# A change to a kernel

A Trainium2 kernel in raw Bass for eight cores. Each change is traced through the code before it is run; then its result is given, and at the end why.

## The inputs

From the reference program:

~~~python
D_MODEL = 1024
BATCH = 8
SEQ = 4096
DEPTH = 1
D_FF = 2816
D_A = D_MODEL
D_B = D_MODEL
GROUP = 128
CONV_A = 31
CONV_B = 3
EPS = 1e-6
SPLITS = (D_A, 2 * D_A, 2 * D_A + D_B, 2 * D_A + 2 * D_B, 2 * D_A + 3 * D_B, 2 * D_A + 3 * D_B + D_MODEL)
D_IN = 2 * D_A + 3 * D_B + 2 * D_MODEL
kernel_name = "macaron_gated_conformer_shortconv_hybrid"
def setup_inputs(seed: int = 0) -> dict:
    key = jax.random.key(seed)
    ks = jax.random.split(key, 24)
    f32 = jnp.float32
    def nrm(k, shape, fan_in):
        return jax.random.normal(k, shape, f32) * (fan_in ** -0.5)
    def gain(k, shape):
        return 1.0 + 0.01 * jax.random.normal(k, shape, f32)
    L = DEPTH
    return {
        "x": jax.random.normal(ks[0], (BATCH, SEQ, D_MODEL), f32),
        "ffn1_norm": gain(ks[1], (L, D_MODEL)),
        "ffn1_w_gate": nrm(ks[2], (L, D_MODEL, D_FF), D_MODEL),
        "ffn1_w_up": nrm(ks[3], (L, D_MODEL, D_FF), D_MODEL),
        "ffn1_w_down": nrm(ks[4], (L, D_FF, D_MODEL), D_FF),
        "mix_norm": gain(ks[5], (L, D_MODEL)),
        "w_in": nrm(ks[6], (L, D_MODEL, D_IN), D_MODEL),
        "a_dw_w": nrm(ks[7], (L, CONV_A, D_A), CONV_A),
        "a_dw_b": 0.01 * jax.random.normal(ks[8], (L, D_A), f32),
        "a_ln_g": gain(ks[9], (L, D_A)),
        "a_ln_b": 0.01 * jax.random.normal(ks[10], (L, D_A), f32),
        "a_w_out": nrm(ks[11], (L, D_A, D_MODEL), D_A),
        "b_conv_w": nrm(ks[12], (L, CONV_B, D_B), CONV_B),
        "b_w_out": nrm(ks[13], (L, D_B, D_MODEL), D_B),
        "w_o": nrm(ks[14], (L, D_MODEL, D_MODEL), D_MODEL),
        "ffn2_norm": gain(ks[15], (L, D_MODEL)),
        "ffn2_w_gate": nrm(ks[16], (L, D_MODEL, D_FF), D_MODEL),
        "ffn2_w_up": nrm(ks[17], (L, D_MODEL, D_FF), D_MODEL),
        "ffn2_w_down": nrm(ks[18], (L, D_FF, D_MODEL), D_FF),
        "final_norm": gain(ks[19], (D_MODEL,)),
    }
~~~

## The kernel

This version passes the check below. Parts that the changes do not touch are left out, as marked.

~~~python
import numpy as np
import concourse.bass as bass
import concourse.mybir as mybir
from contextlib import ExitStack
from concourse.bass_utils import run_bass_kernel_spmd
F32 = mybir.dt.float32
BF16 = mybir.dt.bfloat16
ALU = mybir.AluOpType
AF = mybir.ActivationFunctionType
N_CORES = 8
D = 1024
KC = 8
SEQ = 4096
W = 1024
NB = W // 512
NT = SEQ // W
FF = 2816
FC = FF // 128
DN = 11
CA = 31
CB = 3
HA = CA - 1
HB = CB - 1
EPS = 1e-6
V_FFN1, V_MIX, V_FFN2, V_FINAL = 0, 8, 16, 24
V_ADWB, V_ALNG, V_ALNB, V_ADW = 32, 40, 48, 56
V_BCW = V_ADW + 8 * CA
NV = V_BCW + 8 * CB
RING = 6 // NB
NSLOT = 6
NFP = 5
NSTG = 8
NSQ = 2
NABUF = 2
# ... lines 35 to 40 stand in the diff
RESIDENT = [u for u in UNITS if u[:2] in ((0, 1), (NT - 1, 2))]
HALVED = [u[0] for n, ph in enumerate(PHASES) for u in ph[:1] if u[:2] == (n - 1, 2)]
def span(a):
    if isinstance(a, tuple) and len(a) == 3:
        return a[2] * 512, a[2] * 512 + 512
    return 0, W
def tile(a):
    return a[0] if isinstance(a, tuple) else a
def merged_key(t, e):
    return (t, 0, e) if t in HALVED else t
def parts(t, which):
    return [u for u in UNITS if u[:2] == (t, which)]
# ... lines 53 to 60 left out
    kind, i = pid_key
    if kind in ("gu1", "dn1"):
# ... lines 63 to 84 left out
    for (kind, i), n in PID.items():
        out[n] = np.concatenate(seqs[kind][16 * i:16 * i + 16], axis=1)
    return out
def pack_vecs(inp):
    v = np.zeros((128, NV), np.float32)
    def col(a):
        return np.asarray(a, np.float32).reshape(8, 128).T
# ... lines 92 to 101 left out
    v[:, V_BCW:V_BCW + 8 * CB] = bcw.reshape(CB, 8, 128).transpose(2, 1, 0).reshape(128, 8 * CB)
    return v
MM = 216.0 * NB
SLACK = 400.0
COST_PE = {"f": 16 * MM, "d": 22 * MM, "head": 16 * MM, "tail": 24 * MM, "g": 16 * MM, "m": 16 * MM, "o": 8 * MM,
# ... lines 107 to 113 stand in the diff
    pe = [0.0]
    dve = [0.0]
    taps = []
# ... lines 117 to 122 stand in the diff
    def put(kind, a, b=0):
        order.append((kind, a, b))
# ... lines 125 to 135 stand in the diff
            tap()
    def head():
        if heads and len(taps) <= 12:
            t, j = heads[0]
            if ready["um"] >= t and (t == 0 or ready["ln"] >= 8 * (t - 1) + j):
                heads.pop(0)
                fill(pe[0] + COST_PE["head"])
                put("head", t, j)
                taps.extend((t, j, k) for k in range(1, CA))
    def flush():
        while late and late[0][0] <= 0:
            put(*late.pop(0)[1])
    def main(kind, a, b):
        fill(pe[0] + cost(COST_PE, kind, a))
        put(kind, a, b)
        for x in late:
            x[0] -= 1
        flush()
        head()
        pe[0] = max(pe[0], dve[0] - (RING - 1) * 8 * MM)
    def unit(u, nxt, same, um_for, fin_for, merged):
# ... lines 157 to 163 stand in the diff
                late.append([2, ("os", merged, f + 1)])
                if f == 6:
# ... lines 166 to 171 stand in the diff
                if f == 5:
                    ready["um"] = 0
# ... lines 174 to 188 stand in the diff
                put("um", um_for, d - 1)
        if u == LAST:
            for x in late:
                x[0] = 0
            flush()
# ... lines 194 to 214 stand in the diff
                norm["l2"] = True
            elif norm["la"] == KC:
                put("lp", t, 0)
                put("lp", t, 1)
# ... lines 219 to 244 stand in the diff
        if t not in HALVED:
            for i in range(2):
                put("u", nxt, i)
            main("m", t, KC - 1)
# ... lines 249 to 254 left out
        else:
            main("m", t, KC - 1)
            for e in (0, 1):
                a = merged_key(t, e)
                for i in range(KC):
                    main("o", a, i)
                    late.append([2, ("os", a, i)])
                    if i == KC - 1:
                        late.append([2, ("ro", a, 0)])
# ... lines 264 to 274 stand in the diff
        if p == 0:
            heads.extend((0, j) for j in range(KC))
        for n, u in enumerate(ph):
            same = n + 1 < len(ph)
            nxt = UNITS[UNITS.index(u) + 1] if u != LAST else None
            um_for = p + 1 if not same and p + 1 < NT else None
            unit(u, nxt, same, um_for, fin_for, merged)
            merged = None
            fin_for = u if u[1] == 2 else None
        if p < NT:
            while heads and heads[0][0] == p:
                while len(taps) > 12:
                    tap()
                head()
            if p + 1 < NT:
                heads.extend((p + 1, j) for j in range(KC))
# ... lines 291 to 298 stand in the diff
        U_BUF[_u] = (_p + 1) % 2
class Tables:
    def __init__(self, sem):
        self.num = {}
# ... lines 303 to 306 left out
        num = self.num
        self.group = {}
        self.freed = []
        self.fp = {}
        self.fp_freed = []
        self.sq = {}
        self.stg = {}
        self.stg_list = []
        self.stg_prev = []
        entry, counts, owner = 0, [0] * NSTG, [None] * NSTG
        self.store = {}
# ... lines 318 to 320 left out
        for s in ORDER:
# ... lines 322 to 333 left out
            if fps:
                self.fp[s] = len(self.fp_freed)
                self.fp_freed += [(sem[k], v) for k, v in fps]
            if kind in ("xs", "ds", "os"):
                self.sq[s] = len(self.sq)
            if kind in ("rx", "rd", "ro"):
                self.root[s] = len(self.root) + 1
            if kind in ("xs", "ds", "os") and b == 0 or kind == "lp" and b == 0:
                self.stat[s] = len(self.stat_freed)
                if kind == "lp":
# ... lines 344 to 351 stand in the diff
                if entry % NSTG + wide > NSTG:
                    entry += 1
                e = entry % NSTG
                entry += wide
                counts[e] += 16
                self.stg[s] = (e, wide, counts[e])
                self.stg_list.append(s)
# ... lines 359 to 366 stand in the diff
        at = {}
        self.pos = {}
        for i, s in enumerate(ORDER):
            self.pos[s] = i
        for s in ORDER:
# ... lines 372 to 378 stand in the diff
                keys, own = [("tl", c) for c in range(24 * b // 16, (24 * b + 23) // 16 + 1)], (kind, a)
            elif kind in ("g", "m"):
                keys, own = [("gg" if kind == "g" else "yy", b)], (kind, a)
            elif kind == "o":
                keys, own = [("oo", b // 2)], (kind, a)
# ... lines 384 to 414 left out
        for key, n in self.slab.items():
            first.setdefault(n, self.pos[key[0]])
        for n in self.wb:
            self.back_at.setdefault(first[n], []).append(n)
# ... lines 419 to 427 stand in the diff
            return [("d", u, b) for u in parts(tile(a), 1)]
        if kind in ("u", "d") and a[1] == 2:
            return [("o", merged_key(a[0], e), b) for e in (a[2:] if a[0] in HALVED else (0,))]
        if kind == "fin":
# ... lines 432 to 438 stand in the diff
    nc = bass.Bass("TRN2", target_bir_lowering=False)
    xT = nc.dram_tensor("xT", [NT, KC, 128, W], F32, kind="ExternalInput").ap()
    wpack = nc.dram_tensor("wpack", [NSLAB, 128, SLABW], F32, kind="ExternalInput").ap()
    vecs_d = nc.dram_tensor("vecs", [128, NV], F32, kind="ExternalInput").ap()
    outT = nc.dram_tensor("outT", [NT, KC, 128, W], F32, kind="ExternalOutput").ap()
    wbf = nc.dram_tensor("wbf", [NSLAB, 128, SLABW], BF16).ap()
    hs = nc.dram_tensor("hs", [NT, KC, 128, W], F32).ap()
    with ExitStack() as st:
        def sb(name, shape, dt):
            return st.enter_context(nc.sbuf_tensor(name, shape, dt))
        ub = [sb("ub%d" % i, [128, KC, W], BF16) for i in range(2)]
        reg = sb("reg", [128, 24, W], BF16)
        acc = sb("acc", [128, KC, W], F32)
        abuf = [sb("abuf%d" % i, [128, HA + W], F32) for i in range(NABUF)]
        cxb = [sb("cx%d" % i, [128, HB + W], F32) for i in range(NCX)]
# ... lines 454 to 456 left out
        sq = [sb("sq%d" % i, [128, W], BF16) for i in range(NSQ)]
        fp = [sb("fp%d" % i, [128, W], F32) for i in range(NFP)]
        rsX = sb("rsX", [128, W], F32)
# ... lines 460 to 465 left out
        statp = [st.enter_context(nc.psum_tensor("pst%d" % i, [128, W], F32)) for i in range(2 // NB)]
        S = {k: st.enter_context(nc.semaphore("s_" + k)) for k in SEMS}
        s_load = [st.enter_context(nc.semaphore("s_load%d" % i)) for i in range(NSLOT)]
        s_cast = [st.enter_context(nc.semaphore("s_cast%d" % i)) for i in range(NSLOT)]
        s_stage = [st.enter_context(nc.semaphore("s_stage%d" % i)) for i in range(NSTG)]
# ... lines 471 to 477 stand in the diff
        act = [reg[:, f, :] for f in range(FC)]
        bact = [reg[:, j, :] for j in range(8)]
        aact = [reg[:, 8 + j, :] for j in range(8)]
        mm = [reg[:, 16 + j, :] for j in range(8)]
# ... lines 482 to 491 left out
        def staged(s):
            e, _, count = T.stg[s]
            return s_stage[e], count
        def chunk(s):
            e, wide, _ = T.stg[s]
            return stage[:, e * 512:(e + wide) * 512]
        def wblk(n, c):
# ... lines 499 to 509 stand in the diff
        def rs_for(s):
            kind, a, _ = s
            lo, hi = span(a)
            if kind == "um":
                return rsM[a % 2][:]
            if kind == "fin":
                return rs2[:, lo:hi]
            return (rsX if a[1] == 1 else rs2)[:, lo:hi]
        def root_for(s):
            kind, a, _ = s
            if kind == "um":
# ... lines 521 to 531 stand in the diff
        def roots_before(s):
            found = []
            for half in range(*span(s[1]), 512):
                prev = [o for o in ORDER[:T.pos[s]] if o[0] in ("rx", "rd", "ro") and span(o[1])[0] <= half < span(o[1])[1]
# ... lines 536 to 543 left out
        def tensor_program(pe):
            def block(out, lhs, rhs, first, last, a=None):
                lo, hi = span(a)
# ... lines 547 to 553 left out
            def warm(n):
                for _ in range(n):
                    pe.matmul(ring[RING - 1][:, 0:512], lhsT=ones[:], rhs=act[0][:, 0:512], start=True, stop=True)
            pe.wait_ge(S["ones"], 1)
            pe.wait_ge(S["zero"], 1)
            warm(8)
            for s in ORDER:
# ... lines 561 to 572 stand in the diff
                    else:
                        r = eight(ps(g), n, 0, u, a)
                    r.then_inc(S["gate"], 1)
                    if g + 1 >= RING:
                        pe.wait_ge(*T.freed[g + 1 - RING])
                    eight(ps(g + 1), n, 8, u, a).then_inc(S["up"], 1)
                elif kind == "d":
                    g = T.group[s]
                    pe.wait_ge(*T.freed[g - RING])
                    for f in range(FC):
# ... lines 583 to 588 left out
                        r = block(ps(g), wblk(n, c), act[f], f == 0, f == FC - 1, a)
                    r.then_inc(S["down"], 1)
                elif kind in ("xs", "ds", "os"):
                    if s in T.stat and T.stat[s]:
# ... lines 593 to 599 stand in the diff
                    u = [ub[a % 2][:, k, :] for k in range(KC)]
                    g = T.group[s]
                    pe.wait_ge(*landed(n))
                    if b == 0:
                        pe.wait_ge(S["um"], num["um", a, 7])
                    pe.wait_ge(*T.freed[g - RING])
                    eight(ps(g), n, 8, u).then_inc(S["ag"], 1)
                    pe.wait_ge(*T.freed[g + 1 - RING])
                    eight(ps(g + 1), n, 0, u).then_inc(S["av"], 1)
                elif kind == "tail":
                    u = [ub[a % 2][:, k, :] for k in range(KC)]
                    g = T.group[s]
                    for part, name in enumerate(("bxp", "bcp", "bb")):
                        pe.wait_ge(*T.freed[g + part - RING])
# ... lines 614 to 620 left out
                elif kind == "lp":
                    s0 = ("lp", a, 0)
                    g = T.group[s0]
                    if b == 0:
                        pe.wait_ge(*T.freed[g - RING])
                        pe.wait_ge(*T.stat_freed[T.stat[s] - 1])
                    for j in range(4 * b, 4 * b + 4):
                        pe.wait_ge(S["la"], 2 * num["la", a, j])
# ... lines 629 to 631 left out
                elif kind == "g":
# ... lines 633 to 636 left out
                    pe.wait_ge(*T.freed[g - RING])
                    eight(ps(g), n, 0, u).then_inc(S["ga"], 1)
                    pe.wait_ge(*T.freed[g + 1 - RING])
                    eight(ps(g + 1), n, 8, u).then_inc(S["gb"], 1)
                elif kind == "m":
# ... lines 642 to 644 left out
                    if b == 0:
                        pe.wait_ge(S["aact"], num["ln", a, 7])
                        pe.wait_ge(S["bact"], num["tail", a, 7])
                    pe.wait_ge(*T.freed[g - RING])
                    eight(ps(g), n, 0, aact).then_inc(S["ya"], 1)
                    pe.wait_ge(*T.freed[g + 1 - RING])
                    eight(ps(g + 1), n, 8, bact).then_inc(S["yb"], 1)
                elif kind == "o":
                    n = T.slab[s, ("oo", b // 2)]
                    g = T.group[s]
                    pe.wait_ge(*landed(n))
                    pe.wait_ge(*T.freed[g - RING])
                    for k in range(KC):
                        if b == 0 and (k == 0 or k > 5):
# ... lines 659 to 668 stand in the diff
                if kind in ("xs", "ds", "os"):
# ... lines 670 to 678 stand in the diff
                    elif kind == "ds":
                        d = ("d", a, b)
                        ac.wait_ge(S["h"], num[d])
                        src = acc[:, b, lo:hi] if a in RESIDENT else chunk(d)
                    else:
                        o = ("o", a, b)
                        ac.wait_ge(S["h2"], num[o])
                        src = acc[:, b, lo:hi] if tile(a) == NT - 1 else chunk(o)
# ... lines 687 to 692 stand in the diff
                    for p in roots_before(s):
                        ac.wait_ge(*scaled(p))
                    ac.wait_ge(S["stat"], T.sq[x, a, 7] + 1)
                    ac.activation(out=rs_of(s), in_=statp[0][:, lo:hi], func=AF.Sqrt, bias=EPS, scale=1.0).then_inc(S["root"], 1)
                elif kind == "f":
                    i = T.fp[s]
                    lo, hi = span(a)
                    if i >= NFP:
                        ac.wait_ge(*T.fp_freed[i - NFP])
                    ac.wait_ge(S["gate"], n)
                    ac.activation(out=fp[i % NFP][:, lo:hi], in_=ps(T.group[s])[:, lo:hi], func=AF.Silu).then_inc(S["silu"], 1)
                elif kind == "head":
                    i = T.fp[s]
                    buf = abuf[(n - 1) % NABUF]
                    ac.wait_ge(*T.fp_freed[i - NFP])
                    ac.wait_ge(S["ag"], n)
                    ac.activation(out=fp[i % NFP][:], in_=ps(T.group[s])[:], func=AF.Tanh, scale=0.5).then_inc(S["th"], 1)
                    if n > NABUF:
                        ac.wait_ge(S["tap"], HA * (n - NABUF))
# ... lines 712 to 716 left out
                    ac.activation(out=buf[:, 0:HA], in_=ahist[:, b, :], func=AF.Copy).then_inc(S["hin"], 1)
                    ac.wait_ge(S["glu"], n)
                    ac.wait_ge(S["hin"], n)
                    ac.activation(out=ahist[:, b, :], in_=buf[:, W:W + HA], func=AF.Copy).then_inc(S["hout"], 1)
                    if a == 0:
                        ac.wait_ge(S["half"], 1)
                        ac.wait_ge(S["um"], num["um", 0, 7])
                        ac.wait_ge(*stored(("d", (0, 1), b)))
                    else:
                        ac.wait_ge(S["aact"], num["ln", a - 1, b])
                    ac.activation(out=acc[:, b, :], in_=buf[:, 0:W], func=AF.Identity, scale=col(V_ADW + b * CA),
                                  bias=col(V_ADWB + b)).then_inc(S["tap0"], 1)
                elif kind == "tail":
                    i = T.fp[s]
                    buf = cxb[(n - 1) % NCX]
                    ac.wait_ge(*T.fp_freed[i - NFP])
                    ac.wait_ge(S["bxp"], n)
                    ac.activation(out=fp[i % NFP][:], in_=ps(T.group[s])[:], func=AF.Copy).then_inc(S["bx"], 1)
                    if n > NCX:
                        ac.wait_ge(S["bact"], n - NCX)
                    if a == 0:
                        ac.wait_ge(S["hist"], 2)
                    else:
                        ac.wait_ge(S["cout"], n - KC)
                    ac.activation(out=buf[:, 0:HB], in_=bhist[:, b, :], func=AF.Copy).then_inc(S["cin"], 1)
# ... lines 742 to 747 stand in the diff
                    ac.wait_ge(S["tap"], HA * num["head", a, b])
                    ac.activation(out=aact[b], in_=acc[:, b, :], func=AF.Square).then_inc(S["la"], 1)
                    ac.activation(out=mm[b], in_=acc[:, b, :], func=AF.Copy).then_inc(S["la"], 1)
                elif kind == "l1":
                    ac.wait_ge(S["lp"], 2 * n)
# ... lines 753 to 759 stand in the diff
                elif kind == "g":
                    i = T.fp[s]
                    ac.wait_ge(*T.fp_freed[i - NFP])
                    ac.wait_ge(S["ga"], n)
                    ac.activation(out=fp[i % NFP][:], in_=ps(T.group[s])[:], func=AF.Tanh, scale=0.5).then_inc(S["tha"], 1)
                    ac.wait_ge(*T.fp_freed[i + 1 - NFP])
                    ac.wait_ge(S["gb"], n)
                    ac.activation(out=fp[(i + 1) % NFP][:], in_=ps(T.group[s] + 1)[:], func=AF.Tanh, scale=0.5).then_inc(S["thb"], 1)
        def last_unit(t):
            return PHASES[t][-1]
        def vector_program(ve):
# ... lines 771 to 777 left out
            for s in ORDER:
                kind, a, b = s
                n = num[s]
                if kind == "f":
                    lo, hi = span(a)
# ... lines 783 to 788 left out
                    ve.tensor_tensor(out=act[b][:, lo:hi], in0=fp[T.fp[s] % NFP][:, lo:hi], in1=ps(T.group[s] + 1)[:, lo:hi],
                                     op=ALU.mult).then_inc(S["act"], 1)
                elif kind == "d":
                    lo, hi = span(a)
                    x = acc[:, b, lo:hi] if a in RESIDENT else chunk(s)
# ... lines 794 to 800 stand in the diff
                elif kind in ("rx", "rd", "ro"):
                    ve.wait_ge(S["root"], T.root[s])
                    ve.reciprocal(out=rs_of(s), in_=rs_of(s)).then_inc(S["rstd"], 1)
                elif kind in ("u", "um", "fin"):
                    ve.wait_ge(S["rstd"], T.root[root_for(s)])
                    if kind == "fin":
                        lo, hi = span(a)
                        if a not in RESIDENT:
                            ve.wait_ge(*staged(s))
                        src = acc[:, b, lo:hi] if a in RESIDENT else chunk(s)
                        out, gain = src, V_FINAL
                    elif kind == "um":
                        if b == 0 and a >= 2:
                            ve.wait_ge(S["gb"], num["g", a - 2, 7])
                        if b == 0:
                            ve.wait_ge(S["up"], num["f", um_after(a), FC - 1])
                        if a > 0:
                            ve.wait_ge(*staged(s))
                        out, gain = ub[a % 2][:, b, :], V_MIX
# ... lines 820 to 832 stand in the diff
                        else:
                            ve.wait_ge(*staged(s))
                            src = chunk(s)
                    ve.scalar_tensor_tensor(out=out, in0=src, scalar=col(gain + b), in1=rs_for(s), op0=ALU.mult,
                                            op1=ALU.mult).then_inc(S[kind], 1)
                elif kind == "head":
                    i = T.fp[s]
                    buf = abuf[(n - 1) % NABUF]
# ... lines 841 to 847 left out
                elif kind == "tap":
                    j, k = b
                    h = num["head", a, j]
                    buf = abuf[(h - 1) % NABUF]
                    if k == 1:
                        ve.wait_ge(S["tap0"], h)
                    else:
                        ve.wait_ge(S["tap"], n - 1)
                    ve.scalar_tensor_tensor(out=acc[:, j, :], in0=buf[:, k:k + W], scalar=col(V_ADW + j * CA + k),
                                            in1=acc[:, j, :], op0=ALU.mult, op1=ALU.add).then_inc(S["tap"], 1)
# ... lines 858 to 881 stand in the diff
                    ve.wait_ge(S["mean"], n)
                    ve.tensor_tensor(out=lnr, in0=nmr, in1=nmr, op=ALU.mult).then_inc(S["msq"], 1)
                    ve.wait_ge(S["msq"], n)
                    ve.tensor_tensor(out=lnr, in0=ps(T.group["lp", a, 0])[:], in1=lnr, op=ALU.subtract).then_inc(S["var"], 1)
# ... lines 886 to 892 left out
                elif kind == "ln":
                    ve.wait_ge(S["la"], 2 * num["la", a, b])
                    ve.tensor_tensor(out=acc[:, b, :], in0=acc[:, b, :], in1=lnr, op=ALU.mult).then_inc(S["lmul"], 1)
                    ve.wait_ge(S["lmul"], n)
                    ve.wait_ge(S["nmr"], num["l2", a, 0])
                    ve.tensor_tensor(out=acc[:, b, :], in0=acc[:, b, :], in1=nmr, op=ALU.add).then_inc(S["ladd"], 1)
                elif kind == "m":
# ... lines 900 to 902 left out
                    ve.wait_ge(S["tha"], num["g", a, b])
                    ve.wait_ge(S["ya"], n)
                    ve.scalar_tensor_tensor(out=p[:], in0=p[:], scalar=1.0, in1=ps(g)[:], op0=ALU.add, op1=ALU.mult).then_inc(S["t1"], 1)
                    ve.wait_ge(S["thb"], num["g", a, b])
                    ve.wait_ge(S["yb"], n)
                    ve.scalar_tensor_tensor(out=q[:], in0=q[:], scalar=1.0, in1=ps(g + 1)[:], op0=ALU.add, op1=ALU.mult).then_inc(S["t2"], 1)
                    if b == 0:
                        ve.wait_ge(S["ladd"], num["ln", a, 7])
                    ve.wait_ge(S["t1"], n)
                    ve.wait_ge(S["t2"], n)
                    ve.tensor_tensor(out=mm[b], in0=p[:], in1=q[:], op=ALU.add).then_inc(S["mm"], 1)
                elif kind == "o":
                    ve.wait_ge(*staged(s))
                    ve.wait_ge(S["out"], n)
                    lo, hi = span(a)
                    out = acc[:, b, lo:hi] if tile(a) == NT - 1 else chunk(s)
                    if tile(a) == NT - 1:
                        ve.wait_ge(S["aact"], num["ln", tile(a), b])
# ... lines 921 to 926 stand in the diff
                t = p[0] - 1
                return (S["yb"], num["m", t, 7]) if f == 0 else (S["out"], num["o", merged_key(t, 1), 7])
            if i == 0 or f > 0 or UNITS[i - 1][:2] == u[:2]:
# ... lines 930 to 941 left out
        def gpsimd_program(po):
            for i, s in enumerate(ORDER):
                kind, a, b = s
                for n in T.load_at.get(i, []):
                    if T.casts[n]:
                        if n >= NSLOT:
# ... lines 948 to 975 stand in the diff
                    sp.wait_ge(*landed(n))
                    if w >= NWB:
                        sp.wait_ge(s_back[w % NWB], 16 * (w // NWB))
                    sp.dma_start(out=wbf[PID[T.slabs[n]]], in_=slots[n % NSLOT][:]).then_inc(s_back[w % NWB], 16)
                for n in T.load_at.get(i, []):
                    if not T.casts[n]:
                        key = T.slabs[n]
                        sp.wait_ge(*T.released[n - NSLOT][:2])
                        if n - NSLOT in T.wb:
                            sp.wait_ge(*written(T.slabs[n - NSLOT]))
                        sp.wait_ge(*written(key))
                        sp.dma_start(out=slots[n % NSLOT][:], in_=wbf[PID[key]]).then_inc(s_load[n % NSLOT], 16)
                for m in T.stage_at.get(i, []):
                    t = T.stg_list[m]
                    kind, a, b = t
                    for o in T.stg_prev[m]:
                        if o[0] == "xs":
                            sp.wait_ge(S["sq"], T.sq[o] + 1)
                        elif o[0] in ("u", "um"):
                            sp.wait_ge(S[o[0]], num[o])
                        elif o in T.store:
                            sp.wait_ge(*stored(o))
                            if o[0] == "d":
                                sp.wait_ge(S["sq"], T.sq["ds", o[1], o[2]] + 1)
                            elif o[0] == "o":
                                sp.wait_ge(S["sq"], T.sq["os", o[1], o[2]] + 1)
                        else:
                            sp.wait_ge(S["h2"], num[o])
                    for o in T.sources(t):
                        sp.wait_ge(*stored(o))
                    lo, hi = span(a)
# ... lines 1007 to 1010 left out
                    sp.dma_start(out=chunk(t), in_=x).then_inc(staged(t)[0], 16)
                if s[:2] == ("fin", LAST):
                    lo, hi = span(LAST)
# ... lines 1014 to 1040 left out
~~~

## The check

Each version is built for the chip and then run in the instruction-level simulator with its race detector on. The run must end, and the outputs must be finite and agree with the reference within bounds. A version can fail by a data race, a semaphore race, a deadlock, NaN or inf, wrong values, a read of memory that it has not written, or a refusal by the build. The simulator fills memory that was never written with NaN and refuses most reads of bytes that still belong to an earlier tile. The race detector takes semaphore waits and drains, with what follows from them, as order. Queue order serves between TensorE's matmuls and transposes, except in the row-tile case below; on another engine it does not order a compute instruction's write after an earlier compute instruction's read, whatever the distance. It also counts as data races, when nothing orders them, two engines on one PSUM bank and 32-partition quadrant, reads included; two matmuls from different row tiles of one tiling mode into one bank and quadrant; and two Pool instructions in which different Q7 cores both read or both write the same 16 partitions, the cores being counted from each operand's start partition. A wait on an engine's compute instruction covers its earlier compute instructions. Most reads of SBUF or PSUM bytes last written under another tensor's name are refused, padding included.

## Change 1, to the kernel above

~~~diff
--- before.py
+++ after.py
@@ -35,6 +35,8 @@
 NCX = 1
 NST = 8
 NWB = 6
+NHEAD = 4
+LANDS = 8000.0
 PHASES = [[(1, 1), (2, 1)], [(3, 1, 0), (0, 2)], [(3, 1, 1), (1, 2)], [(2, 2, 0), (2, 2, 1)], [(3, 2, 0), (3, 2, 1)]]
 UNITS = [(0, 1)] + [u for ph in PHASES for u in ph]
 LAST = UNITS[-1]
@@ -107,7 +109,7 @@
            "xs": MM, "ds": MM, "os": MM, "lp": 8 * MM}
 _TT = (W + 145) / 0.96
 _ST = (W + 207) / 0.96
-COST_DVE = {"f": _TT, "d": _TT, "u": _ST, "um": _ST, "fin": _ST, "head": _TT, "tail": 2 * _TT + 2 * _ST + (W / 2 + 150) / 0.96,
+COST_DVE = {"f": _TT, "d": _TT, "u": _ST, "um": _ST, "fin": _ST, "head": _TT, "tail": _TT, "tb": 2 * _ST + _TT,
             "l1": 3 * _TT, "l2": W * 6.4 + _TT, "ln": 2 * _TT, "m": 3 * _TT, "o": _TT, "rx": W * 6.4, "rd": W * 6.4, "ro": W * 6.4}
 def plan():
     order = []
@@ -117,6 +119,7 @@
     heads = []
     late = []
     ready = {"um": -1, "ln": -1}
+    clock = []
     def cost(table, kind, a):
         c = table.get(kind, 0.0)
         return c / 2 + (80.0 if table is COST_DVE else 0.0) if c and span(a) != (0, W) else c
@@ -125,11 +128,17 @@
         pe[0] += cost(COST_PE, kind, a)
         if kind in COST_DVE:
             at = pe[0] if kind in COST_PE else 0.0
+            if kind == "tail":
+                at -= 8 * MM
             dve[0] = max(dve[0], at) + cost(COST_DVE, kind, a)
+        if kind == "sw":
+            ready["ln"] = 8 * a + b
+        clock.append((pe[0], dve[0]))
     def tap():
         t, j, k = taps.pop(0)
         order.append(("tap", t, (j, k)))
         dve[0] += _ST
+        clock.append((pe[0], dve[0]))
     def fill(until):
         dve[0] = max(dve[0], pe[0])
         while taps and dve[0] + _ST <= until + SLACK:
@@ -157,7 +166,7 @@
         first_xs = 3 if merged is None else 11
         every = 2 if merged is None else 1
         other = nxt is not None and nxt[:2] == u[:2] and same
-        for f in range(FC):
+        for f in range(NHEAD if u == (0, 1) else 0, FC):
             main("f", u, f)
             if merged is not None and f < 7:
                 main("o", merged, f + 1)
@@ -166,6 +175,7 @@
                     late.append([2, ("ro", merged, 0)])
             if fin_for is not None and 1 <= f < 9:
                 put("fin", fin_for, f - 1)
+                late.append([2, ("fs", fin_for, f - 1)])
             if u == (1, 1) and 2 <= f < 6:
                 put("um", 0, 2 * f - 4)
                 put("um", 0, 2 * f - 3)
@@ -174,15 +184,17 @@
             if other and 6 <= f < 14:
                 put("u", nxt, f - 6)
             if nxt is not None and nxt[1] == 1 and nxt[2:] != (1,):
+                if u == (0, 1):
+                    first_xs, every = NHEAD + 1, 1
                 if first_xs <= f < first_xs + 8 * every and (f - first_xs) % every == 0:
                     put("xs", nxt[0], (f - first_xs) // every)
                 if f == 20:
                     put("rx", nxt[0])
         for d in range(KC):
             main("d", u, d)
-            late.append([1, ("ds", u, d)])
+            late.append([2, ("ds", u, d)])
             if d == KC - 1:
-                late.append([1, ("rd", u, 0)])
+                late.append([2, ("rd", u, 0)])
             if same and not other:
                 put("u", nxt, d)
             elif um_for is not None and d > 0:
@@ -194,21 +206,14 @@
             for k in range(KC):
                 put("fin", u, k)
     def mixer(t, nxt, um_for, fin_for):
-        fill(pe[0] + COST_PE["tail"])
-        put("tail", t, 0)
-        if um_for is not None:
-            put("um", um_for, KC - 1)
-            ready["um"] = um_for
-        for x in late:
-            x[0] = 0
-        flush()
+        whole = [0]
         norm = {"la": 0, "lp": False, "l2": False, "ln": 0}
         def norm_step(forced):
             if norm["l2"]:
-                for _ in range(3):
+                for _ in range(2):
                     if norm["ln"] < KC:
                         put("ln", t, norm["ln"])
-                        ready["ln"] = 8 * t + norm["ln"]
+                        late.append([1, ("sw", t, norm["ln"])])
                         norm["ln"] += 1
             elif norm["lp"]:
                 put("l2", t)
@@ -219,26 +224,38 @@
                 put("l1", t)
                 norm["lp"] = True
             else:
-                while forced and taps:
+                while forced and taps and taps[0][0] == t:
                     tap()
-                whole = taps[0][1] if taps else KC
                 for _ in range(4):
-                    if norm["la"] < whole:
+                    if norm["la"] < whole[0]:
                         put("la", t, norm["la"])
                         norm["la"] += 1
-        norm_step(False)
-        for j in range(1, KC):
-            main("tail", t, j)
+        for j in range(KC):
+            whole[0] = taps[0][1] if taps and taps[0][0] == t else KC
+            fill(pe[0] + COST_PE["tail"] - 8 * MM)
+            put("tail", t, j)
+            for x in late:
+                x[0] -= 1
+            if j == 0 and um_for is not None:
+                put("um", um_for, KC - 1)
+                ready["um"] = um_for
+            flush()
             norm_step(j >= 3)
+            if taps:
+                tap()
+            put("tb", t, j)
+            if j >= 3:
+                head()
+            pe[0] = max(pe[0], dve[0] - (RING - 1) * 8 * MM)
         main("g", t, 0)
         norm_step(True)
         for i in range(1, KC):
             main("g", t, i)
             norm_step(True)
             if fin_for is not None:
-                put("fin", fin_for, i - 1)
-                if i == KC - 1:
-                    put("fin", fin_for, i)
+                for k in range(i - 1, i + 1 if i == KC - 1 else i):
+                    put("fin", fin_for, k)
+                    late.append([2, ("fs", fin_for, k)])
             if i < KC - 1:
                 main("m", t, i - 1)
         main("m", t, KC - 2)
@@ -264,11 +281,14 @@
                     if e == 1 and i >= 4:
                         put("u", nxt, 2 * i - 8)
                         put("u", nxt, 2 * i - 7)
-    for k in range(KC):
-        put("xs", 0, k)
-    put("rx", 0)
-    for k in range(KC):
-        put("u", (0, 1), k)
+    for e in (0, 1):
+        for k in range(KC):
+            put("xs", (0, 0, e), k)
+        put("rx", (0, 0, e))
+        for k in range(KC):
+            put("u", (0, 1, e), k)
+        for f in range(NHEAD):
+            main("f", (0, 1, e), f)
     unit((0, 1), (1, 1), True, None, None, None)
     fin_for = merged = None
     for p, ph in enumerate(PHASES):
@@ -291,8 +311,8 @@
             mixer(p, PHASES[p + 1][0], p + 1 if p + 1 < NT else None, fin_for)
             fin_for = None
             merged = None if p in HALVED else p
-    return order
-ORDER = plan()
+    return order, clock
+ORDER, CLOCK = plan()
 U_BUF = {(0, 1): 1}
 for _p, _ph in enumerate(PHASES):
     for _u in _ph:
@@ -344,8 +364,8 @@
                     self.stat_freed.append((sem["mean"], n // 2 + 1))
                 else:
                     self.stat_freed.append((sem["root"], len(self.root) + 1))
-            staged = kind in ("xs", "um", "fin") or kind in ("u", "d") and a not in RESIDENT or kind == "o"
-            if kind in ("xs", "um") and a == 0 or kind == "fin" and a in RESIDENT:
+            staged = kind in ("xs", "um", "fin") or kind in ("u", "d") and a[:2] != (0, 1) and a not in RESIDENT or kind == "o"
+            if kind in ("xs", "um") and tile(a) == 0 or kind == "fin" and a in RESIDENT:
                 staged = False
             if staged:
                 wide = (span(a)[1] - span(a)[0]) // 512
@@ -359,8 +379,8 @@
                 self.stg_prev.append([o for n, o in enumerate(owner[e:e + wide]) if o is not None and (n == 0 or o != owner[e])])
                 for n in range(wide):
                     owner[e + n] = s
-            if kind == "d" and a[:2] != (NT - 1, 2) or kind == "fin" and a != LAST or kind == "o" and tile(a) != NT - 1:
-                self.store[s] = len(self.store)
+            if kind == "ds" and a[:2] != (NT - 1, 2) or kind == "fs" or kind == "os" and tile(a) != NT - 1:
+                self.store[{"ds": "d", "fs": "fin", "os": "o"}[kind], a, b] = len(self.store)
         self.slabs = []
         self.slab = {}
         self.released = []
@@ -372,7 +392,7 @@
             kind, a, b = s
             if kind in ("f", "d"):
                 keys = [("gu%d" % a[1], b)] if kind == "f" else [("dn%d" % a[1], c) for c in range(22 * b // 16, (22 * b + 21) // 16 + 1)]
-                own = (kind, a)
+                own = (kind, (0, 1) if a[:2] == (0, 1) else a)
             elif kind == "head":
                 keys, own = [("hd", b)], (kind, a)
             elif kind == "tail":
@@ -419,9 +439,16 @@
         self.stage_at = {}
         at = 0
         for m, s in enumerate(self.stg_list):
-            i = max([self.pos[o] + 1 for o in self.stg_prev[m]] + [self.pos[o] + 12 for o in self.sources(s)] + [0])
-            at = max(at, min(i, self.pos[s]))
+            free = max([self.after(o, 1000.0 if o[0] in ("xs", "u", "um") or o not in self.store else LANDS) for o in self.stg_prev[m]]
+                       + [self.after(o, LANDS) for o in self.sources(s)] + [0])
+            at = max(at, min(free, self.pos[s]))
             self.stage_at.setdefault(at, []).append(m)
+    def after(self, s, ns):
+        i = self.pos[s]
+        until = max(CLOCK[i]) + ns
+        while i < len(ORDER) - 1 and CLOCK[i][0] < until:
+            i += 1
+        return i
     def sources(self, s):
         kind, a, b = s
         if kind == "um" or kind == "o":
@@ -432,7 +459,7 @@
             return [("d", a, b)]
         return []
 SEMS = ["gate", "up", "silu", "act", "down", "h", "av", "ag", "th", "hin", "hout", "tap0", "glu", "tap", "bxp", "bcp", "bb",
-        "bx", "cin", "cout", "cx", "v", "bact", "ga", "gb", "tha", "thb", "ya", "yb", "t1", "t2", "mm", "out", "h2",
+        "bx", "cin", "cout", "cx", "v0", "v", "bact", "ga", "gb", "tha", "thb", "ya", "yb", "t1", "t2", "mm", "out", "h2",
         "sq", "stat", "root", "rstd", "u", "um", "fin", "la", "lp", "mean", "msq", "var", "lvar", "lroot", "lrs", "nmr", "lmul", "ladd", "aact",
         "ones", "zero", "hist", "vec", "half"]
 def build():
@@ -471,7 +498,7 @@
         s_store = [st.enter_context(nc.semaphore("s_store%d" % i)) for i in range(NST)]
         s_out = st.enter_context(nc.semaphore("s_final"))
         s_back = [st.enter_context(nc.semaphore("s_back%d" % i)) for i in range(NWB)]
-        s_x0 = [st.enter_context(nc.semaphore("s_x%d" % i)) for i in range(KC)]
+        s_x0 = [st.enter_context(nc.semaphore("s_x%d" % i)) for i in range(2 * KC)]
         T = Tables(S)
         num = T.num
         H = W // 2
@@ -499,11 +526,13 @@
             return slots[n % NSLOT][:, (c % 16) * 128:(c % 16 + 1) * 128]
         def col(c):
             return vecs[:, c:c + 1]
+        def u_buf(a):
+            return 1 if a[:2] == (0, 1) else U_BUF[a]
         def rs_of(s):
             kind, a, _ = s
             lo, hi = span(a)
             if kind == "rx":
-                return rsX[:]
+                return rsX[:, lo:hi]
             if kind == "ro":
                 return rs2[:, lo:hi]
             return (rsM[a[0] % 2] if a[1] == 1 else rs2)[:, lo:hi]
@@ -521,11 +550,13 @@
                 return ("rd", parts(a, 1)[-1], 0)
             if kind == "fin":
                 return ("rd", a, 0)
+            if a[:2] == (0, 1):
+                return ("rx", (0, 0, a[2]), 0)
             return ("rx", a[0], 0) if a[1] == 1 else ("ro", merged_key(*(a + (0,))[::2]), 0)
         def scaled(s):
             kind, a, _ = s
             if kind == "rx":
-                return S["u"], num["u", parts(a, 1)[-1], 7]
+                return S["u"], num["u", parts(a, 1)[-1] if tile(a) == a else (0, 1, 1), 7]
             if kind == "ro":
                 return S["u"], num["u", parts(tile(a), 2)[-1] if tile(a) == a else (a[0], 2, a[2]), 7]
             return (S["um"], num["um", a[0], 7]) if a[1] == 1 else (S["fin"], num["fin", a, 7])
@@ -561,12 +592,12 @@
                 kind, a, b = s
                 if kind == "f":
                     n = T.slab[s, ("gu%d" % a[1], b)]
-                    u = [ub[U_BUF[a]][:, k, :] for k in range(KC)]
+                    u = [ub[u_buf(a)][:, k, :] for k in range(KC)]
                     g = T.group[s]
                     pe.wait_ge(*landed(n))
                     if g >= RING:
                         pe.wait_ge(*T.freed[g - RING])
-                    if b == 0:
+                    if b == 0 and a != (0, 1):
                         for k in range(KC):
                             pe.wait_ge(S["u"], num["u", a, k])
                             r = block(ps(g), wblk(n, k), u[k], k == 0, k == KC - 1, a)
@@ -593,7 +624,7 @@
                         pe.wait_ge(*T.stat_freed[T.stat[s] - 1])
                     pe.wait_ge(S["sq"], T.sq[s] + 1)
                     block(statp[0], ones[:], sq[T.sq[s] % NSQ][:], b == 0, b == KC - 1, a).then_inc(S["stat"], 1)
-                    if kind == "xs" and a == 0 and b % 2 == 1:
+                    if kind == "xs" and a == (0, 0, 0) and b % 2 == 1:
                         warm(2 if b < 7 else 10)
                 elif kind == "head":
                     n = T.slab[s, ("hd", b)]
@@ -659,10 +690,16 @@
                             pe.wait_ge(S["mm"], num["m", tile(a), max(k, 5)])
                         r = block(ps(g), wblk(n, 8 * (b % 2) + k), mm[k], k == 0, k == KC - 1, a)
                     r.then_inc(S["out"], 1)
+        def store(ac, s, dst, src):
+            m = T.store[s]
+            if m >= NST:
+                ac.wait_ge(s_store[m % NST], 16 * (m // NST))
+            ac.dma_start(out=dst, in_=src).then_inc(s_store[m % NST], 16)
         def scalar_program(ac):
             ac.dma_start(out=vecs[:], in_=vecs_d).then_inc(S["vec"], 16)
-            for k in (1, 3, 5, 7):
-                ac.dma_start(out=acc[:, k, :], in_=xT[0, k]).then_inc(s_x0[k], 16)
+            for e in (0, 1):
+                for k in (1, 3, 5, 7):
+                    ac.dma_start(out=acc[:, k, e * H:(e + 1) * H], in_=xT[0, k, :, e * H:(e + 1) * H]).then_inc(s_x0[8 * e + k], 16)
             for s in ORDER:
                 kind, a, b = s
                 n = num[s]
@@ -670,9 +707,9 @@
                     i = T.sq[s]
                     lo, hi = span(a)
                     if kind == "xs":
-                        if a == 0:
-                            ac.wait_ge(s_x0[b], 16)
-                            src = acc[:, b, :]
+                        if tile(a) == 0:
+                            ac.wait_ge(s_x0[8 * a[2] + b], 16)
+                            src = acc[:, b, lo:hi]
                         else:
                             ac.wait_ge(*staged(s))
                             src = chunk(s)
@@ -687,6 +724,15 @@
                     if i >= NSQ:
                         ac.wait_ge(S["stat"], i - NSQ + 1)
                     ac.activation(out=sq[i % NSQ][:, lo:hi], in_=src, func=AF.Square).then_inc(S["sq"], 1)
+                    if kind == "ds" and d in T.store:
+                        store(ac, d, hs[a[0], b, :, lo:hi], src)
+                    elif kind == "os" and o in T.store:
+                        store(ac, o, hs[tile(a), b, :, lo:hi], src)
+                elif kind == "fs":
+                    fin = ("fin", a, b)
+                    lo, hi = span(a)
+                    ac.wait_ge(S["fin"], num[fin])
+                    store(ac, fin, outT[a[0], b, :, lo:hi], acc[:, b, lo:hi] if a in RESIDENT else chunk(fin))
                 elif kind in ("rx", "rd", "ro"):
                     x = {"rx": "xs", "rd": "ds", "ro": "os"}[kind]
                     lo, hi = span(a)
@@ -742,6 +788,8 @@
                     ac.wait_ge(S["cx"], n)
                     ac.wait_ge(S["cin"], n)
                     ac.activation(out=bhist[:, b, :], in_=buf[:, W:W + HB], func=AF.Copy).then_inc(S["cout"], 1)
+                    ac.wait_ge(*T.fp_freed[i + 1 - NFP])
+                    ac.activation(out=fp[(i + 1) % NFP][:], in_=buf[:, 0:W], func=AF.Copy, scale=col(V_BCW + b * CB)).then_inc(S["v0"], 1)
                 elif kind == "la":
                     unit = last_unit(a)
                     ac.wait_ge(S["down"], num["d", unit, 7])
@@ -753,7 +801,7 @@
                     ac.activation(out=nmr, in_=statp[0][:], func=AF.Copy).then_inc(S["mean"], 1)
                     ac.wait_ge(S["lvar"], n)
                     ac.activation(out=lnr, in_=lnr, func=AF.Sqrt, bias=EPS, scale=1.0).then_inc(S["lroot"], 1)
-                elif kind == "ln":
+                elif kind == "sw":
                     ac.wait_ge(S["ladd"], n)
                     ac.activation(out=aact[b], in_=acc[:, b, :], func=AF.Silu, bias=col(V_ALNB + b),
                                   scale=col(V_ALNG + b)).then_inc(S["aact"], 1)
@@ -794,7 +842,7 @@
                     if a not in RESIDENT:
                         ve.wait_ge(*staged(s))
                     elif b == 0:
-                        ve.wait_ge(S["sq"], T.sq["xs", 0, 7] + 1 if a == (0, 1) else T.sq["os", merged_key(*(a + (0,))[::2]), 7] + 1)
+                        ve.wait_ge(S["sq"], T.sq["xs", (0, 0, 1), 7] + 1 if a == (0, 1) else T.sq["os", merged_key(*(a + (0,))[::2]), 7] + 1)
                     ve.wait_ge(S["down"], n)
                     ve.scalar_tensor_tensor(out=x, in0=ps(T.group[s])[:, lo:hi], scalar=0.5, in1=x, op0=ALU.mult,
                                             op1=ALU.add).then_inc(S["h"], 1)
@@ -820,13 +868,13 @@
                         src = chunk(s) if a > 0 else acc[:, b, :]
                     else:
                         if b == 0:
-                            if a != (0, 1):
+                            if a[:2] != (0, 1):
                                 ve.wait_ge(*u_after(a))
-                            else:
+                            elif a[2] == 0:
                                 ve.wait_ge(S["vec"], 16)
                         lo, hi = span(a)
-                        out, gain = ub[U_BUF[a]][:, b, lo:hi], V_FFN1 if a[1] == 1 else V_FFN2
-                        if a in RESIDENT:
+                        out, gain = ub[u_buf(a)][:, b, lo:hi], V_FFN1 if a[1] == 1 else V_FFN2
+                        if a in RESIDENT or a[:2] == (0, 1):
                             src = acc[:, b, lo:hi]
                             if a[1] == 2:
                                 ve.wait_ge(S["h2"], num["o", merged_key(*(a + (0,))[::2]), b])
@@ -858,24 +906,27 @@
                 elif kind == "tail":
                     i = T.fp[s]
                     g = T.group[s]
-                    buf, v = cxb[(n - 1) % NCX], fp[(i + 1) % NFP]
-                    wc = V_BCW + b * CB
+                    buf = cxb[(n - 1) % NCX]
                     if n > NCX:
                         ve.wait_ge(S["cout"], n - NCX)
+                        ve.wait_ge(S["v0"], n - NCX)
                     ve.wait_ge(S["bx"], n)
                     ve.wait_ge(S["bcp"], n)
                     ve.tensor_tensor(out=buf[:, HB:HB + W], in0=fp[i % NFP][:], in1=ps(g + 1)[:], op=ALU.mult).then_inc(S["cx"], 1)
-                    ve.wait_ge(*T.fp_freed[i + 1 - NFP])
-                    ve.wait_ge(S["cin"], n)
-                    ve.wait_ge(S["cx"], n)
-                    ve.tensor_scalar_mul(out=v[:], in0=buf[:, 0:W], scalar1=col(wc)).then_inc(S["v"], 1)
+                elif kind == "tb":
+                    i = T.fp["tail", a, b]
+                    g = T.group["tail", a, b]
+                    buf, v = cxb[(n - 1) % NCX], fp[(i + 1) % NFP]
+                    wc = V_BCW + b * CB
+                    ve.wait_ge(S["v0"], n)
                     for k in (1, 2):
-                        ve.wait_ge(S["v"], 3 * (n - 1) + k)
+                        if k == 2:
+                            ve.wait_ge(S["v"], 2 * n - 1)
                         ve.scalar_tensor_tensor(out=v[:], in0=buf[:, k:k + W], scalar=col(wc + k), in1=v[:], op0=ALU.mult,
                                                 op1=ALU.add).then_inc(S["v"], 1)
                     if b == 0:
                         ve.wait_ge(S["down"], num["d", last_unit(a), 7])
-                    ve.wait_ge(S["v"], 3 * n)
+                    ve.wait_ge(S["v"], 2 * n)
                     ve.wait_ge(S["bb"], n)
                     ve.tensor_tensor(out=bact[b], in0=v[:], in1=ps(g + 2)[:], op=ALU.mult).then_inc(S["bact"], 1)
                 elif kind == "l1":
@@ -921,6 +972,8 @@
                     ve.scalar_tensor_tensor(out=out, in0=ps(T.group[s])[:, lo:hi], scalar=0.5, in1=chunk(s), op0=ALU.mult,
                                             op1=ALU.add).then_inc(S["h2"], 1)
         def before_unit(u, f):
+            if u[:2] == (0, 1):
+                return None
             i = UNITS.index(u)
             p = [n for n, ph in enumerate(PHASES) if u == ph[0]]
             if p and p[0] > 0:
@@ -948,28 +1001,16 @@
                             po.wait_ge(*T.released[n - NSLOT][:2])
                             if n - NSLOT in T.wb:
                                 po.wait_ge(*written(T.slabs[n - NSLOT]))
-                        if n in (0, 1):
-                            po.wait_ge(s_x0[4 * n + 2], 16)
-                            po.wait_ge(s_x0[4 * n + 3], 16)
+                        if n == 0:
+                            po.wait_ge(s_x0[6], 16)
+                            po.wait_ge(s_x0[7], 16)
+                        elif n == 1:
+                            po.wait_ge(s_x0[8 + 6], 16)
                         po.dma_start(out=slots[n % NSLOT][:], in_=wpack[PID[T.slabs[n]]]).then_inc(s_cast[n % NSLOT], 16)
-                if s in T.store:
-                    m = T.store[s]
-                    lo, hi = span(a)
-                    if m >= NST:
-                        po.wait_ge(s_store[m % NST], 16 * (m // NST))
-                    if kind == "d":
-                        po.wait_ge(S["h"], num[s])
-                        src, dst = acc[:, b, lo:hi] if a in RESIDENT else chunk(s), hs[a[0], b, :, lo:hi]
-                    elif kind == "o":
-                        po.wait_ge(S["h2"], num[s])
-                        src, dst = chunk(s), hs[tile(a), b, :, lo:hi]
-                    else:
-                        po.wait_ge(S["fin"], num[s])
-                        src, dst = acc[:, b, lo:hi] if a in RESIDENT else chunk(s), outT[a[0], b, :, lo:hi]
-                    po.dma_start(out=dst, in_=src).then_inc(s_store[m % NST], 16)
         def sync_program(sp):
-            for k in (0, 2, 4, 6):
-                sp.dma_start(out=acc[:, k, :], in_=xT[0, k]).then_inc(s_x0[k], 16)
+            for e in (0, 1):
+                for k in (0, 2, 4, 6):
+                    sp.dma_start(out=acc[:, k, e * H:(e + 1) * H], in_=xT[0, k, :, e * H:(e + 1) * H]).then_inc(s_x0[8 * e + k], 16)
             for i, s in enumerate(ORDER):
                 for n in T.back_at.get(i, []):
                     w = T.wb[n]
~~~

### Trace

1. Hunks in order.
- Constants: `NHEAD = 4`, `LANDS = 8000.0`.
- COST_DVE: "tail" is split into "tail" and "tb". `clock` is recorded per ORDER entry.
- `unit`: (0,1) starts at f=4. "fs" entries are added. The ds/rd delay goes from 1 to 2.
- `mixer`: the tail loop is rewritten, `ln` goes two per step, "sw" is late, and `whole` moves to the loop head.
- Start: xs, rx, u and f for (0,0,e) and (0,1,e), in column halves of acc, sq, rsX and ub[1].
- Tables: `store` is keyed at ds/fs/os, and `after` places stage loads.
- Semaphores: v0 is new and s_x doubles to 16.
- `u_buf`, `rs_of`, `root_for` and `scaled` learn the halves.
- PE: f waits, and warm after xs.
- ACT: issues the stores, computes v0 into fp, and runs Silu under "sw".
- DVE: tail/tb split, v counted two per trip.
- Pool: stores removed. SP: halved x loads.

2. Start halves. Both queues load `acc[:, k, e * H:(e + 1) * H]` with `s_x0[8 * e + k]`. ACT waits `s_x0[8 * a[2] + b], 16` before the Square of `acc[:, b, lo:hi]`. For e=1, b=7 that is sem 15, and `2 * KC` = 16 exist. DVE u reads the same half after rstd, which follows stat, hence sq, hence the load. Closed.

3. f on (0,1). For (0,1,e), f=0 waits each `num["u", a, k]`, and e=1 does the same. The remaining f=4..21 reads both halves on PE after those waits. Slab ownership maps all three keys to (f,(0,1)). The act wait inside "d" stands among the left-out lines, so the missing key ("f",(0,1),0) cannot be judged there.

4. Stores on ACT. ds waits `S["h"], num[d]`, squares, then DMAs from the same source; os does the same with h2, and fs waits fin, then DMAs. `store` waits `s_store[m % NST], 16 * (m // NST)` before each reuse, so one DMA per semaphore is in flight. May a stage load wait on a store queued behind its own consumer? Take d and u alternating, each two entries wide: d0 at 0-1, u0 at 2-3, d1 at 4-5, u1 at 6-7, d2 at 0-1. The load for d2 needs the store of d0, issued after main d2. That ds needs h of d0 and a free sq slot, not DVE's d2, so it runs. For fin in an f unit with xs: fin at f3, xs f3, fin f4, fin f5, then xs at f5 takes the fin-f3 entry. Its fs is flushed inside main f5, before that xs. Closed.

5. acc reuse. Head a=0 writes acc on ACT after `um` 7 and `stored(("d", (0, 1), b))`. um follows the root, hence stat, hence the Square reads; stored covers the DMA read. Later heads wait `aact`, counted per "sw", in the same order as "ln".

6. tail/tb with one cxb. DVE tail n writes buf after tb n-1 read it on the same engine. tb waits `S["v"], 2 * n` before bact, so those reads are complete. ACT's v0 read is covered by `S["v0"], n - NCX`. The cin write waits bact n-1, which follows v0. v0's fp slot waits `T.fp_freed[i + 1 - NFP]`, three tails back when nothing intervenes. v counts: trip 1 gives 1 and 2, trip 2 waits 3 and 4. Closed.

7. Does every ln precede the first m? PE at m, b=0 waits `S["aact"], num["ln", a, 7]`, and m0 is placed right after step g1. DVE m0 waits `S["ya"], n`. If ln 6 or 7 stands after m0 in ORDER, DVE waits at m0 for ya, PE for aact, and aact needs that ln behind m0 on DVE. That would be a closed cycle.

8. Count the steps: j0..j7, g0, g1 make ten. With two ln per step, ln takes four, l2 one and lp/l1 one, so la must reach 8 by the end of j3. If taps are gone early: la 4 at j0, 8 at j1, lp j2, l2 j3, ln j4..j7. That is fine, and sw7 flushes soon after.

9. If taps of tile t are still pending at the start of j3: `whole[0] = taps[0][1]` gives at most 7. The forced drain inside norm_step empties taps but leaves whole[0] stale, and `if norm["la"] < whole[0]` stops at 7 at most. j4 makes la 8, j5 lp, j6 l2, j7 ln 0-1, g0 ln 2-3, g1 ln 4-5, then m0. ln 6 and 7 follow g2. The removed code computed whole after the drain and put three ln per step, which closed exactly at g1.

10. Do taps survive to j3 anywhere? The shortest window is phase 3, which has only two half units. One half f gives PE 3456 ns, DVE about 690, tap 1282: two taps; 44 of them less those with u, fin and rd give about 67. Sixteen half d give 3 each, 48. Eight heads give about 36. The g and m of mixer 2 give about 45, the half o about 11. The sum is about 207 of the 240 taps, so some 20 to 40 are left at the entry to mixer 3. The drain loop before it allows up to 12 plus 30.

11. Drain before j3 in mixer 3. j0: fill up to pe+6912+400 gives about 5 taps, plus one. After the tail and tb DVE is about 3 us ahead, so j1 gives 3+1. j2 loses some to rd, about 1 to 3 plus one. The total is near 12 to 14, fewer than the estimate left. So whole[0] is probably 7 at j3, and step 9 applies. The estimate is by hand and could be off by a dozen taps.

12. For tile 0, the window runs from f5 of (1,1) through two full units, roughly 476 us of PE against 425 us of DVE, so its taps are nearly done by then. Tiles 1 and 2 have one and a half units. Tile 3 is the exposed one.

13. Weighing. Stores, halves and the tail split close by printed waits. The one open place is the normalisation pacing: a stale `whole[0]` at j3 and two ln per step put ln 6-7 behind m0, a cycle between PE, DVE and ACT. Given the tap estimate for tile 3, the forecast is that the run stops in deadlock; should the taps end earlier, it passes.

Verdict before the run: it deadlocks (chance of passing: 37 in 100).

### Result

The version deadlocked.

~~~text
DeadlockException: Deadlock detected!
simulate(): machine quiescent with 5 timeline(s) still parked — deadlock:
  Core 0: PE waits for ACT, ACT waits for PE.
  Core 0: PE is stuck at I-14039 (EventSemaphore, just before kernel.py:579): s_aact (Sem153) is 30 and must be >= 32. ACT I-18509 (Activation, kernel.py:806) would add 1, but comes 9 instructions after I-18500, where ACT is stuck; 1 more instruction would add to it.
  Core 0: ACT is stuck at I-18500 (EventSemaphore, just before kernel.py:812): s_ga (Sem124) is 26 and must be >= 27. PE I-14092 (Matmult, kernel.py:579) would add 1, but comes 53 instructions after I-14039, where PE is stuck; 5 more instructions would add to it.
  Core 0: DVE is stuck at I-23066 (EventSemaphore, just before kernel.py:956): s_ya (Sem128) is 24 and must be >= 25. PE I-14057 (Matmult, kernel.py:579) would add 1, but comes 18 instructions after I-14039, where PE is stuck; 7 more instructions would add to it.
  Core 0: PL is stuck at I-26211 (EventSemaphore, just after kernel.py:1009): barrier_Pool_Activation_PE_DVE_SP_gather (Sem96) is 0 and must be >= 4. ACT I-26202 (Drain, just after kernel.py:742) would add 1, but comes 328 instructions after I-18500, where ACT is stuck; 3 more instructions would add to it.
  Core 0: SP is stuck at I-25862 (EventSemaphore, just before kernel.py:1028): s_yb (Sem129) is 24 and must be >= 25. PE I-14074 (Matmult, kernel.py:579) would add 1, but comes 35 instructions after I-14039, where PE is stuck; 7 more instructions would add to it.
~~~

## Trying a fix

Step 9 names it. PE at m(3,0) needs `s_aact` 32 and has 30, so six of tile 3's Silus ran; sw 6 and 7 follow g(3,2) on ACT (`s_ga` 27). DVE waits `s_ya` 25 ahead of ln 6 and 7. The bound `whole[0]` must become `KC` after the forced drain.

~~~diff
--- before.py
+++ after.py
@@ -227,4 +227,6 @@
                 while forced and taps and taps[0][0] == t:
                     tap()
+                if forced:
+                    whole[0] = KC
                 for _ in range(4):
                     if norm["la"] < whole[0]:
~~~

At most 42 taps enter a mixer, so `whole[0]` starts at 6 or more and la stands at 6 or more before j3. With the patch la reaches 8 at j3, then lp j4, l2 j5, ln in pairs from j6 to g1; sw 6 and 7 precede g2 on ACT. The margin is exact, with no step spare. The last units and a late race report are the remaining risk, since the deadlock hid them. Chance of passing: 77 in 100.

The patched version passed the check.

The run confirms the order at `m`, b = 0, and no later fault showed; the patched version was not run on a chip. The patch cures the fault and keeps two `ln` per step. With it, `la` for all the channels left at j3 sits ahead of tail 4 on ACT and waits for the drained taps. The printed `plan` asserts nowhere that the exact margin at g1 holds. No other place shows this slip.

## Why change 1 failed

The rule is from the code: PE's `m` at b=0 waits `S["aact"], num["ln", a, 7]`, so all eight `sw` of a tile must stand on ACT ahead of any work that waits for PE's later instructions, here g2. The removed code read `whole` after the forced drain and put three `ln` per step, which kept them there.

A chip would hang: the Trainium skill's page on debugging hangs names unsatisfiable semaphore waits as a cause, and its PSUM page makes ScalarE and VectorE queues strict FIFO.

The trace in hindsight. The forecast of a deadlock was right, and step 9 decided it. Step 7's DVE cycle is real; the message names its ACT side.

Step 9 is false in "which closed exactly at g1". For its own case the removed code reached la 8 at j3, lp j4, l2 j5, and `ln` 0-2, 3-5, 6-7 at j6, j7, g0. Only la below 4 on entering j3 would have ended at g1. The patched version, with two `ln` per step, is the one that ends exactly at g1.

Steps 10 and 11 were rough estimates; the result settles that tile 3 was late and, with `aact` past 24, that tiles 0 to 2 got through. Step 3 left the `act` wait in "d" to unseen lines.

Step 6 is wrong in "three tails back": `i + 1 - NFP` is i - 4, and with fp entries i and i + 1 taken by each tail that is the tail two back. The wait is printed all the same, so nothing rests on it. Step 4's case of `fin` beside `xs` never arises: `fin_for` reaches only the f loops of (2, 2, 1) and (3, 2, 1), where `nxt` is not a unit that gets `xs`.

To carry over. When a scheduling change lowers the work issued per step or samples a limit before the drain that alters it, recount the steps in the late case up to the first consumer that waits for the whole set. Check every in-order queue for producers left behind that consumer.
